# A change to a kernel

A Trainium2 kernel in raw Bass. Each change is traced through the code before it is run; then its result is given, and at the end why.

## The inputs

From the reference program:

~~~python
D_MODEL = 1024
BATCH = 1
SEQ = 256
DEPTH = 2
GRID_W = 64
CTX_LEN = 256
HEAD_DIM = 64
A_HEADS = 4
A_VDIM = 2 * HEAD_DIM
A_WIDTH = A_HEADS * A_VDIM
B_HEADS = 8
B_KV_HEADS = 2
B_REP = B_HEADS // B_KV_HEADS
B_WIDTH = B_HEADS * HEAD_DIM
A_Q_COLS = A_HEADS * 2 * HEAD_DIM
A_K_COLS = A_HEADS * 2 * HEAD_DIM
A_V_COLS = A_WIDTH
B_Q_COLS = B_HEADS * HEAD_DIM
B_K_COLS = B_KV_HEADS * HEAD_DIM
B_V_COLS = B_KV_HEADS * HEAD_DIM
IN_COLS = A_Q_COLS + A_K_COLS + A_V_COLS + B_Q_COLS + B_K_COLS + B_V_COLS
IN_SPLITS = (A_Q_COLS,
             A_Q_COLS + A_K_COLS,
             A_Q_COLS + A_K_COLS + A_V_COLS,
             A_Q_COLS + A_K_COLS + A_V_COLS + B_Q_COLS,
             A_Q_COLS + A_K_COLS + A_V_COLS + B_Q_COLS + B_K_COLS)
MIX_WIDTH = A_WIDTH + B_WIDTH
CONV_WIDTH = 3
MLP_HIDDEN = 4 * D_MODEL
ROPE_THETA = 10000.0
ROPE_FREQS = HEAD_DIM // 4
Q_BLOCK = 128
N_EVEN = (DEPTH + 1) // 2
N_ODD = DEPTH // 2
N_MOD = 6
EPS = 1e-6
DEPTH_2 = 1
def setup_inputs(seed=0):
    out = dict(first_inputs(seed))
    for name, value in second_inputs(seed + 1).items():
        if name != "x":
            out[name + "_2"] = value
    return out
def setup_inputs(seed=0):
    import zlib
    import numpy as np
    out = dict(_drawn_inputs(seed))
    spreads = {}
    factors = {'diff_lambda': 8.0,
     'diff_subln_g': 8.0,
     'q_norm_g': 8.0,
     'k_norm_g': 8.0,
     'conv_b': 8.0,
     'moba_q_gain_2': 5.832,
     'moba_k_gain_2': 4.59,
     'ffn_norm_g_2': 8.0,
     'peer_w_q_2': 3.982,
     'peer_sub_keys_2': 3.956,
     'peer_u_2': 4.364,
     'peer_v_2': 3.966}
    for name, (base, spread) in spreads.items():
        noise = np.random.default_rng([zlib.crc32(name.encode()), seed]).standard_normal(out[name].shape)
        drawn = base * np.exp(spread * noise) if base else spread * noise
        out[name] = __import__('jax').numpy.asarray(drawn.astype(out[name].dtype))
    for name, factor in factors.items():
        out[name] = (out[name] * factor).astype(out[name].dtype)
    return out
~~~

## The kernel

This version passes the check below. Parts that the changes do not touch are left out, as marked.

~~~python
from contextlib import ExitStack, contextmanager
import numpy as np
import concourse.bass as bass
from concourse import mybir
F32 = mybir.dt.float32
F32R = mybir.dt.float32r
U32 = mybir.dt.uint32
ALU = mybir.AluOpType
ACT = mybir.ActivationFunctionType
AX_X = mybir.AxisListType.X
P = 128
T = 256
# ... lines 13 to 23 left out
TOPK = 16
HID_TILES = 4 * D // P
MASKED = -1e30
TAKEN = -3.0e38
FIRST_GATED = 44
GROUPS = T // 4
HOT_BANKS = 3
GATED_UNITS = N_EXP - FIRST_GATED
ADA_UNITS = 48
EARLY_ADA = 8
ASIDE = 2 * ADA_UNITS - 2 * EARLY_ADA
SCALE_DVE = (0, 1, 2, 3, 4)
SCALE_POOL = (5, 6, 7)
SCALE_LOADS = (0, 5, 1, 6, 2, 3, 7, 4)
PROJ_TILES = [(0, 0), (0, 1), (1, 0), (1, 1), (2, 0), None, (3, 0), (3, 1), (4, 0), (4, 1)]
FRONT_PROJ = len(PROJ_TILES)
N_PROJ = 18
ASIDE_SLOTS = 3
ASIDE_PER_PROJ = [0, 1, 1, 2, 2, 2, 2, 2, 2, 2]
ASIDE_PER_MAP = [2, 1] * 8
ASIDE_FRONT = sum(ASIDE_PER_PROJ)
ASIDE_MLP = 24
PAIRED = 16
ASIDE_FROM = 8
def aside_after(n):
    return range(sum(ASIDE_PER_PROJ[:n]), sum(ASIDE_PER_PROJ[:n + 1]))
def aside_at_map(m):
    return range(ASIDE_FRONT + sum(ASIDE_PER_MAP[:m]), ASIDE_FRONT + sum(ASIDE_PER_MAP[:m + 1]))
def tile_done(n):
    here, after = PROJ_TILES[n], (PROJ_TILES + [None])[n + 1]
    if here is None or (after is not None and after[0] == here[0]):
        return None
    return here[0]
STAGES = [("ada0", EARLY_ADA), ("proj", N_PROJ), ("attn_out", 8), ("mlp0", 64),
          ("conv_in", 24), ("conv_out", 8), ("mlp1", 64), ("in2_qk", 16), ("in2_v", 8), ("in2_gates", 28),
          ("ret_out", 8), ("moba_out", 4), ("out2", 8), ("peer_q", 16), ("peer_keys", 2),
          ("peer_u", N_EXP), ("peer_v", N_EXP)]
FIRST_UNIT = {}
N_UNITS = 0
for _name, _n in STAGES:
    FIRST_UNIT[_name] = N_UNITS
    N_UNITS += _n
LATE_V = FIRST_UNIT["in2_gates"] + 8
def gate_at(n):
    return FIRST_UNIT["in2_gates"] + (n if n < 8 else n + 4)
PROJ_UNIT = [FIRST_UNIT["proj"] + _n for _n in range(N_PROJ)]
SPLIT_STAGES = ("attn_out", "mlp0", "conv_in", "conv_out", "mlp1",
                "in2_qk", "in2_v", "in2_gates", "ret_out", "moba_out", "out2", "peer_q", "peer_u", "peer_v")
IS_SPLIT = [_name in SPLIT_STAGES for _name, _n in STAGES for _ in range(_n)]
SPLIT_NO = np.cumsum(IS_SPLIT).tolist()
SPLIT_IN_SLOT = [sum(IS_SPLIT[v] for v in range(_u % RING, _u + 1, RING)) for _u in range(N_UNITS)]
PARAM = {}
N_PARAM = 0
for _name, _n in (("c", 16), ("ada_b0", 48), ("ada_b1", 48), ("ln_g", 32), ("ln_b", 32), ("mix_g", 8),
                  ("ffn_g", 8), ("conv_w", 24), ("conv_b", 8), ("subln_g", 1), ("qn_g", 1), ("kn_g", 1),
                  ("mq_g", 1), ("mk_g", 1)):
    PARAM[_name] = N_PARAM
    N_PARAM += _n
CONST = {}
N_CONST = 0
for _name, _n in (("ident", P), ("mean_64", P), ("mean_128", P), ("rot_2d", P), ("rot_1d", P),
                  ("iota", P), ("iota16", TOPK), ("flip", P), ("cos_2d", T), ("sin_2d", T), ("cos_1d", T), ("sin_1d", T)):
    CONST[_name] = N_CONST
    N_CONST += _n
DIST = 384
DEC = 384
SH1, SC1, G1, SH2, SC2, G2 = range(0, 48, 8)
ASIDE_ORDER = [(0, at + k) for at in (G1, SH2, SC2, G2) for k in range(8)]
ASIDE_ORDER += [(1, at + k) for at in (SH1, SC1, G1, SH2, SC2, G2) for k in range(8)]
PAIRED_FROM = ASIDE_FRONT + 8
ASIDE_DONE = sum(ASIDE_PER_MAP) + ASIDE_FRONT
def column_of(k):
    return ASIDE_ORDER[k if k < PAIRED_FROM else k + PAIRED]
def paired_column(k):
    return ASIDE_ORDER[PAIRED_FROM + k]
MIX_ORDER = (4, 5, 6, 7, 0, 1, 2, 3)
MIX_TILES_AT = {4: 1, 5: 2, 6: 3, 7: 4, 0: 5, 1: 5, 2: 6, 3: 6}
TURN_ORDER = (0, 1, 4, 5, 2, 3, 6, 7)
FIRST_ORDER = (0, 4, 1, 5, 2, 6, 3, 7)
TURN_BANKS = (6, 7, 0, 1)
# ... lines 104 to 110 stand in the diff
    return 4 * min(GROUPS, -(-4 * (k + 1) // 5))
EARLY_BANKS = (4, 5)
B_MAPS = 2 * 8
MAPS = B_MAPS + 2 * 4
A_BANKS = (2, 3, 7, 0, 1)
def single_bank(j, i):
    return A_BANKS[(2 * j + i) % len(A_BANKS)]
def rotation_bank(t):
    return 6 if t <= 3 else 2
def filler_bank(f):
    return (3, 7)[f % 2]
class Count:
    def __init__(self):
        self.n, self.i, self.per = 0, None, 0
    def add(self, k=1):
        self.n += k
        return self.now()
    def now(self):
        return self.n if self.i is None else self.i * self.per + self.n
@contextmanager
def rolled(eng, trips, counts):
    was = {c: c.n for c, _ in counts}
    with eng.Fori(0, trips) as i:
        for c, per in counts:
            c.i, c.per = i, per
        yield i
        for c, per in counts:
            assert c.n - was[c] == per, (c.n, was[c], per)
    for c, per in counts:
        c.i, c.n = None, was[c] + per * trips
def build(nc, stream, x_t, x_rows, ctx_t, params, consts, decay, lam_in, rel_bias, onehot, dist_mask, scale_w, aside_w, c_rows, ln_rows,
          bias_rows, gate_cols, out):
    with ExitStack() as ctx:
        at = {}
        def sb(name, shape, dt=F32):
            t = ctx.enter_context(nc.sbuf_tensor(name, shape, dt))
            at[name] = nc.sbuf_base - 4 * int(np.prod(shape[1:]))
            return t
        def rounded(name, like, shape, skip=0):
            return nc.alloc_sbuf_tensor_at(name, shape, F32R, offset=at[like] + 4 * skip)
        def sem(name):
            return ctx.enter_context(nc.semaphore(name))
        ring = sb("ring", [P, RING, UNIT])
        ring_hi = sb("ring_hi", [P, RING, UNIT], F32R)
        arena = sb("arena", [P, N_EXP * T])
        late = sb("late", [P, 4096])
        resid = sb("resid", [P, 2, D])
        h = sb("h", [P, KC, T])
        par = sb("par", [P, N_PARAM])
        cst = sb("cst", [P, N_CONST])
        mod = [sb(f"mod{l}", [P, 48, 2]) for l in range(2)]
        cact = sb("cact", [P, KC, 2])
        small = sb("small", [P, 160])
        gate_hi = sb("gate_hi", [P, T])
        gate_lo = sb("gate_lo", [P, T])
        ring_lo = rounded("ring_lo", "ring", [P, RING, UNIT])
        arena_r = rounded("arena_r", "arena", [P, 21504])
        late_r = rounded("late_r", "late", [P, 2048])
        h_lo = rounded("h_lo", "h", [P, KC, T])
        gate_r = rounded("gate_r", "gate_lo", [P, T])
        e_pair = rounded("e_pair", "late", [P, 4, 2 * T], 2048)
        hot1_hi = [rounded("hot1_hi_a", "late", [P, 4, P], 2048), rounded("hot1_hi_b", "cst", [P, 4, P], CONST["cos_2d"])]
        hot1_lo = [rounded("hot1_lo_a", "late", [P, 4, P], 2560), rounded("hot1_lo_b", "cst", [P, 4, P], CONST["cos_1d"])]
        hot2 = [rounded("hot2_a", "late", [P, 4, P], 3072), rounded("hot2_b", "cst", [P, 4, P], CONST["mean_64"])]
        def param(name, k=0, n=1):
            a = PARAM[name] + k
            return par[:, a:a + n]
        def const(name, n=P):
            return cst[:, CONST[name]:CONST[name] + n]
        def area(at, *shape):
            size = int(np.prod(shape))
            a = arena[:, at:at + size]
            if len(shape) == 2:
                a = a.rearrange("p (a b) -> p a b", b=shape[1])
            if len(shape) == 3:
                a = a.rearrange("p (a b c) -> p a b c", b=shape[1], c=shape[2])
            return a
        g_rows = [area(19456, 2, D), area(25600, 2, D)]
        ln_at = [area(21504, 2, D), area(27648, 2, D)]
        xn = area(23552, 2, D)
# ... lines 191 to 199 left out
        rstd = area(30720, 2, 512)
        h_hi_1 = arena_r[:, 10752:12800].rearrange("p (a b) -> p a b", a=KC)
        h_hi_2 = arena_r[:, 19456:21504].rearrange("p (a b) -> p a b", a=KC)
        h_hi_3 = late_r[:, :].rearrange("p (a b) -> p a b", a=KC)
        hid_hi = arena_r[:, 12800:13824].rearrange("p (a b) -> p a b", a=4)
        hid_lo = arena_r[:, 13824:14848].rearrange("p (a b) -> p a b", a=4)
        mix_hi = late_r[:, :].rearrange("p (a b) -> p a b", a=KC)
        mix_lo = arena_r[:, 17408:19456].rearrange("p (a b) -> p a b", a=KC)
        conv_hi = arena_r[:, 2048:4096].rearrange("p (a b) -> p a b", a=KC)
        conv_lo = arena_r[:, 8208:10256].rearrange("p (a b) -> p a b", a=KC)
        ret_hi = arena_r[:, 0:2048].rearrange("p (a b) -> p a b", a=KC)
        ret_lo = arena_r[:, 16384:18432].rearrange("p (a b) -> p a b", a=KC)
        att_hi = arena_r[:, 13312:14336].rearrange("p (a b) -> p a b", a=4)
        att_lo = arena_r[:, 18432:19456].rearrange("p (a b) -> p a b", a=4)
        merged_hi = arena_r[:, 19456:21504].rearrange("p (a b) -> p a b", a=KC)
        merged_lo = arena_r[:, 10240:12288].rearrange("p (a b) -> p a b", a=KC)
        hcat = area(0, KC, 2 * T)
        zq = area(4096, 8, T)
        zk = area(6144, 5, 2 * T)
        av = area(8704, 4, 512)
        bv = area(10752, 4, P)
        pexp = area(11264, 4, 512)
        attn = area(13312, 2, 512)
        attn_t = area(14336, 2, 4, T)
        o_a = area(16384, 4, T)
        conv_z = area(0, 24, T)
        conv_u = area(6144, KC, T + 2)
        zz = area(0, 40, T)
        rv = area(10240, 2, D)
        mv = area(12288, 2, 512)
        dec = area(13312, 8, DEC)
        ret = area(16384, 8, T)
        sdec = area(31744, 2, DEC)
        m_attn = area(28672, 2, T)
        m_attn_t = area(11264, 2, 2, T)
        y_a = area(2048, KC, T)
        qp = area(0, 16, T)
        act_e = area(0, N_EXP, T)
        QUARTER = 3 * N_EXP * T // 4
        sco = area(QUARTER, 2, 16, P)
        cand = area(QUARTER + 4096, 8, TOPK * TOPK)
        early_row = area(14336, EARLY_ADA // 4, 512)
        aside = [area(31744, UNIT), area(25600, UNIT), late[:, 2048:3072]]
        paired = [area(26624, UNIT), resid[:, 0, :], resid[:, 1, :]]
        c_all = area(28672, UNIT)
        cc_all = area(26624, UNIT)
        scale_in = area(4096, 8, UNIT)
        scale_out = {**{k: area(16384 + UNIT * k, UNIT) for k in SCALE_DVE},
                     **{k: area(23552 + UNIT * n, UNIT) for n, k in enumerate(SCALE_POOL)}}
        bias = late[:, 0:2048].rearrange("p (h k) -> p h k", h=8)
        rowbuf = late[:, 3072:3072 + DIST]
        relb = late[:, 3456:3464]
        lamb = late[:, 3464:3720].rearrange("p (a n) -> p a n", a=4)
        lamw = late[:, 3720:3848].rearrange("p (a n) -> p a n", a=2)
        dmask = late[:, 2048:2048 + DIST]
        oneh = late[:, 2432:2432 + DIST]
        e_hi, e_lo = e_pair[:, :, 0:T], e_pair[:, :, T:2 * T]
        i1_t, i2_t = late[:, 3584:3840], late[:, 3840:4096]
        top_v = late[:, 2816:3072].rearrange("p (h c k) -> p h c k", h=8, c=2)
        top_i = late[:, 3072:3328].rearrange("p (h c k) -> p h c k", h=8, c=2)
        top_iu = late[:, 3328:3584].bitcast(U32).rearrange("p (h k) -> p h k", h=16)
        best_v = late[:, 3584:3712].rearrange("p (h k) -> p h k", h=8)
        best_u = late[:, 3712:3840].bitcast(U32)
        pick = late[:, 3968:4096]
        found = [cst[:, CONST["cos_2d"] + 384 * i:CONST["cos_2d"] + 384 * (i + 1)].rearrange("p (a n) -> p a n", a=3) for i in range(2)]
        nmax, sums, inv = small[:, 0:32], small[:, 32:64], small[:, 64:96]
        lam2, nlam, gsub = small[:, 96:98], small[:, 98:99], small[:, 99:100]
        mqg, qng = small[:, 100:101], small[:, 101:102]
        sc1p = small[:, 104:120].rearrange("p (k c) -> p k c", c=2)
        gs, bs = small[:, 120:128], small[:, 128:136]
        mean_var = small[:, 136:140].rearrange("p (t a) -> p t a", t=2)
        neg_mean = mean_var[:, 0, 0:1]
        row_total = small[:, 102:104]
        row_scale, row_shift = small[:, 140:142], small[:, 142:144]
        row_sums, eps_col = small[:, 144:148].rearrange("p (t a) -> p t a", t=2), small[:, 148:149]
        root_shift = small[:, 149:151]
        exps = small[:, 152:160]
        ps = ctx.enter_context(nc.psum_tensor("ps", [P, 8, 512], F32))
        turn_ps = [ps[:, TURN_BANKS[kc // 2], kc % 2 * T:(kc % 2 + 1) * T] for kc in range(KC)]
        iota_ps = ps[:, 3, 0:P]
# ... lines 280 to 286 stand in the diff
        iota16_ps = ps[:, 7, 0:TOPK]
        landed = [sem(f"landed{s}") for s in range(RING)]
        hi_ready = sem("hi_ready")
        lo_ready = [sem(f"lo_ready{s}") for s in range(RING)]
        units_begun = sem("units_begun")
        full = [sem(f"full{b}") for b in range(8)]
        emptied = [sem(f"emptied{b}") for b in range(8)]
        params_in = sem("params_in")
        inputs = sem("inputs")
        bias_in = sem("bias_in")
        cact_ready = sem("cact_ready")
        c_in = [sem(f"c_in{c}") for c in range(2)]
        scale_w_in = [sem(f"scale_w_in{k}") for k in range(8)]
        scale_product = sem("scale_product")
        scale_sum = sem("scale_sum")
        ident_in = sem("ident_in")
        consts_in = sem("consts_in")
        x_in = sem("x_in")
        ctx_in = sem("ctx_in")
        c_all_ready = sem("c_all_ready")
        aside_in = [sem(f"aside_in{k}") for k in range(ASIDE_SLOTS)]
        paired_in = [sem(f"paired_in{k}") for k in range(ASIDE_SLOTS)]
        paired_product = sem("paired_product")
        paired_done = sem("paired_done")
        aside_done = sem("aside_done")
        gate_column = sem("gate_column")
        gate_turned = sem("gate_turned")
        gate_out = [sem(f"gate_out{l}") for l in range(2)]
        sin_ready = sem("sin_ready")
        rstd_ready = sem("rstd_ready")
        h_dve = sem("h_dve")
        h_act = sem("h_act")
        gate_rows_in = [sem(f"gate_rows_in{l}") for l in range(2)]
        x_rows_in = sem("x_rows_in")
        ln_rows_in = [sem(f"ln_rows_in{r}") for r in range(4)]
        tile_ready = sem("tile_ready")
        stat_ready = sem("stat_ready")
        dev_ready = sem("dev_ready")
        scale_ready = sem("scale_ready")
        affine = sem("affine")
        x_ready = sem("x_ready")
        ret_hi_ready = sem("ret_hi_ready")
        ret_lo_ready = sem("ret_lo_ready")
        att_ready = sem("att_ready")
        x_squared = sem("x_squared")
        pool_step = sem("pool_step")
        resid_done = sem("resid_done")
        dve_step = sem("dve_step")
        act_step = sem("act_step")
        squared = sem("squared")
        var_ready = sem("var_ready")
        std_ready = sem("std_ready")
        centred = sem("centred")
        qk_ready = sem("qk_ready")
        nmax_ready = sem("nmax_ready")
        exp_ready = sem("exp_ready")
        attn_ready = sem("attn_ready")
        mix_ready = sem("mix_ready")
        o_ready = sem("o_ready")
        hid_ready = sem("hid_ready")
        hid_hi_ready = sem("hid_hi_ready")
        hid_lo_ready = sem("hid_lo_ready")
        e_hi_ready = sem("e_hi_ready")
        e_lo_ready = sem("e_lo_ready")
        lam_sum = sem("lam_sum")
        mod_cols = sem("mod_cols")
        row_ready = sem("row_ready")
        row_out = sem("row_out")
        dec_in = sem("dec_in")
        block1_done = sem("block1_done")
        sdec_ready = sem("sdec_ready")
        topk_done = sem("topk_done")
        half_found = sem("half_found")
        iota_ready = sem("iota_ready")
        hot_ready = sem("hot_ready")
        unit_gated = sem("unit_gated")
        dve_rows = sem("dve_rows")
        stored = sem("stored")
        gate_exp = sem("gate_exp")
        mark = {}
        def at_trip(i, per, value):
            return value if i is None else i * per + value
        def unit_hi(act, u, i=None):
            s = u % RING
            act.wait_ge(landed[s], at_trip(i, 16 * TRIP // RING, 16 * (u // RING + 1)))
            act.activation(ring_hi[:, s, :], ring[:, s, :], ACT.Copy).then_inc(hi_ready, 1)
        def unit_lo(eng, u, i=None):
            s = u % RING
            eng.wait_ge(hi_ready, at_trip(i, TRIP, SPLIT_NO[u]))
            eng.tensor_tensor(ring_lo[:, s, :], ring[:, s, :], ring_hi[:, s, :],
                              ALU.subtract).then_inc(lo_ready[s], 1)
        block = ctx.enter_context(nc.Block())
        @block.tensor
        def _(pe):
            fills = [Count() for _ in range(8)]
            n_squared = Count()
            def start_fill(b):
                if fills[b].i is not None:
                    assert fills[b].n > 0
                if fills[b].n:
                    pe.wait_ge(emptied[b], fills[b].now())
            def unit(u, i=None):
                s = u % RING
                pe.wait_ge(landed[s], at_trip(i, 16 * TRIP // RING, 16 * (u // RING + 1)))
                return ring[:, s, :]
            def split_unit(u, i=None):
                pe.wait_ge(hi_ready, at_trip(i, TRIP, SPLIT_NO[u]))
                return ring_hi[:, u % RING, :], ring_lo[:, u % RING, :]
            def wait_unit_lo(u, i=None):
                pe.wait_ge(lo_ready[u % RING], at_trip(i, TRIP // RING, SPLIT_IN_SLOT[u]))
            def k_tile(u, rhs, bank, i=None, at=0, done=True):
                w = unit(u, i)
                if at == 0:
                    start_fill(bank)
                for kc in range(KC):
                    r = rhs(kc)
                    n = r.shape[-1]
                    m = pe.matmul(ps[:, bank, at:at + n], w[:, kc * P:(kc + 1) * P], r, start=kc == 0, stop=kc == KC - 1)
                    if kc == 0:
                        m.then_inc(units_begun, 1)
                if done:
                    m.then_inc(full[bank], 1)
                    fills[bank].add()
            def h_tile(u, h_hi, bank, i=None):
                w_hi, w_lo = split_unit(u, i)
                start_fill(bank)
                for w, x in ((w_hi, h_hi), (w_hi, h_lo), (w_lo, h_hi)):
                    if w is w_lo:
                        wait_unit_lo(u, i)
                    for kc in range(KC):
                        begin = w is w_hi and x is h_hi and kc == 0
                        m = pe.matmul(ps[:, bank, 0:T], w[:, kc * P:(kc + 1) * P], x[:, kc, :], start=begin,
                                      stop=w is w_lo and kc == KC - 1)
                        if begin:
# ... lines 421 to 430 stand in the diff
                for part in range(2):
                    for n in range(2):
                        w = split_unit(u + n)[part]
                        b = 4 + n
                        if part == 0:
                            start_fill(b)
                        else:
                            wait_unit_lo(u + n)
                        for kc in FIRST_ORDER:
                            if n == 0 and part == 0:
                                pe.wait_ge(h_dve if kc < 4 else h_act, 2 + 4 * r + kc % 4 + 1)
                            m = pe.matmul(ps[:, b, 0:T], w[:, kc * P:(kc + 1) * P], h_hi[:, kc, :],
                                          start=part == 0 and kc == 0, stop=False)
                            if n == 0 and part == 0 and kc == 0:
                                m.then_inc(units_begun, 1)
                for b in (0, 6, 7, 1):
                    pe.wait_ge(emptied[b], fills[b].now())
                for n in range(2):
                    w_hi, _ = split_unit(u + n)
                    for kc in range(KC):
                        m = pe.matmul(ps[:, 4 + n, 0:T], w_hi[:, kc * P:(kc + 1) * P], h_lo[:, kc, :], start=False,
                                      stop=kc == KC - 1)
                        if n == 1 and kc == 0:
                            m.then_inc(units_begun, 1)
                    m.then_inc(full[4 + n], 1)
                    fills[4 + n].add()
            def rows_product(w, x, tt, halves=(0, 1), start=False, stop=False, begin=False):
                for half in halves:
                    b = 2 * tt + half
                    m = pe.matmul(ps[:, b, :], x[:, tt * P:(tt + 1) * P], w[:, half * 512:(half + 1) * 512], start=start,
                                  stop=stop, skip_group_check=True)
                    if begin and half == halves[0]:
                        m.then_inc(units_begun, 1)
                    if stop:
                        m.then_inc(full[b], 1)
            def rows_unit(u, x_hi, x_lo, wait_hi, wait_lo, i=None, first=False):
                w_hi, w_lo = split_unit(u, i)
                wait_hi()
                rows_product(w_hi, x_hi, 0, start=first, begin=True)
                rows_product(w_hi, x_hi, 1, start=first)
                wait_lo()
                rows_product(w_hi, x_lo, 1)
                rows_product(w_hi, x_lo, 0)
                wait_unit_lo(u, i)
                rows_product(w_lo, x_hi, 0)
                rows_product(w_lo, x_hi, 1)
            def rows_group(u, x_his, x_los, waits_hi, waits_lo):
                for k in range(GROUP):
                    w_hi, w_lo = split_unit(u + k)
                    waits_hi[k]()
                    rows_product(w_hi, x_his[k], 0, begin=k == 0)
                    waits_lo[k]()
                    rows_product(w_hi, x_los[k], 0)
                    wait_unit_lo(u + k)
                    rows_product(w_lo, x_his[k], 0, stop=k == GROUP - 1)
                pieces = [(0, (0, 1)), (1, (0,)), (2, (0,)), (3, (0,)), (1, (1,)), (2, (1,)), (3, (1,))]
                for k, halves in pieces:
                    w_hi, w_lo = split_unit(u + k)
                    begin = (k, halves[0]) in ((1, 0), (2, 1), (3, 1))
                    rows_product(w_hi, x_his[k], 1, halves, begin=begin)
                    rows_product(w_hi, x_los[k], 1, halves)
                    rows_product(w_lo, x_his[k], 1, halves, stop=k == GROUP - 1)
                for b in range(4):
                    fills[b].add()
            def turn_rows():
                def turn(tt, order):
                    for kc in order:
                        if tt == 1 and kc % 4 == 0:
                            pe.wait_ge(emptied[2 + kc // 4], rows[2 + kc // 4])
                        b = TURN_BANKS[kc // 2]
                        if kc % 2 == 0:
                            start_fill(b)
                        t = pe.transpose(turn_ps[kc][:, tt * P:(tt + 1) * P], xn[:, tt, kc * P:(kc + 1) * P], const("ident"))
                        if kc % 2 == 1:
                            t.then_inc(full[b], 1)
                            fills[b].add()
                    mark["turned", n_norm.n, tt] = [fills[b].n for b in range(8)]
                rows = [fills[b].n for b in range(4)]
                mark["rows", n_norm.n] = rows
                keep_busy(6, IDLE_PRODUCTS[n_norm.n][0])
                for b in (0, 1):
                    pe.wait_ge(emptied[b], rows[b])
# ... lines 513 to 520 stand in the diff
                start_fill(bank)
                pe.matmul(shape, lhs, rhs, start=True, stop=True).then_inc(full[bank], 1)
                fills[bank].add()
            def bias_row():
                one(7, relb[0:32, 0:8], oneh[0:32, :], ps[0:8, 7, 0:DIST])
            pe.wait_ge(cact_ready, 1)
            def early_rows(g):
                b = EARLY_BANKS[g]
                start_fill(b)
                for k4 in range(4):
                    w = unit(FIRST_UNIT["ada0"] + 4 * g + k4)
                    for k2 in range(2):
                        kc = 2 * k4 + k2
                        m = pe.matmul(ps[0:2, b, :], cact[:, kc, :], w[:, k2 * 512:(k2 + 1) * 512],
                                      start=kc == 0, stop=kc == KC - 1)
                        if k2 == 0:
                            m.then_inc(units_begun, 1)
                m.then_inc(full[b], 1)
                fills[b].add()
            def early_columns(g):
                pe.wait_ge(emptied[EARLY_BANKS[g]], fills[EARLY_BANKS[g]].now())
                b = 6 + g % 2
                start_fill(b)
                for q in range(4):
                    m = pe.matmul(ps[:, b, 2 * q:2 * q + 2], early_row[0:2, g, q * P:(q + 1) * P],
                                  const("ident")[0:2, 0:2], start=True, stop=True)
                m.then_inc(full[b], 1)
                fills[b].add()
            for g in range(EARLY_ADA // 4):
                early_rows(g)
                if g == 0:
                    pe.wait_ge(ident_in, 16)
                else:
                    early_columns(g - 1)
# ... lines 555 to 560 stand in the diff
                pe.wait_ge(sin_ready, t + 1)
                one(b, const("rot_2d"), rope_s[t % 2].rearrange("p a b -> p (a b)")[:, 0:n], ps[:, b, 0:n])
            def head_squares(t):
                pe.wait_ge(squared, n_squared.add())
                if t == 0:
                    start_fill(2)
                for q in range(4):
                    c = 8 * t + 2 * q
                    m = pe.matmul(ps[:, 2, c:c + 2], sq[:, 2 * t + q // 2, (q % 2) * P:(q % 2 + 1) * P],
                                  const("mean_64")[:, 0:P:HEAD], start=True, stop=True)
                if t == 2:
                    m.then_inc(full[2], 1)
                    fills[2].add()
            def spread_roots(t):
                b = (3, 1, 0)[t]
                pe.wait_ge(rstd_ready, 1)
                start_fill(b)
                for q in range(4):
                    c = 8 * t + 2 * q
                    for g in range(2):
                        m = pe.matmul(ps[HEAD * g:HEAD * (g + 1), b, q * P:(q + 1) * P],
                                      rstd[:, 0, c + g:c + g + 1].broadcast_to([P, HEAD]), const("ident"),
                                      start=True, stop=True)
                m.then_inc(full[b], 1)
                fills[b].add()
            def value_tile(u, bank, tts):
                w = unit(u)
                if 0 in tts:
                    start_fill(bank)
                for tt in tts:
                    for kc in range(KC):
                        m = pe.matmul(ps[:, bank, tt * P:(tt + 1) * P], hcat[:, kc, tt * P:(tt + 1) * P],
                                      w[:, kc * P:(kc + 1) * P], start=kc == 0, stop=kc == KC - 1)
                        if tt == 0 and kc == 0:
                            m.then_inc(units_begun, 1)
                if 3 in tts:
                    m.then_inc(full[bank], 1)
                    fills[bank].add()
            def key_tile(u, bank, half):
                w = unit(u)
                if half == 0:
                    start_fill(bank)
                for kc in range(4 * half, 4 * half + 4):
                    m = pe.matmul(ps[:, bank, :], w[:, kc * P:(kc + 1) * P], hcat[:, kc, :], start=kc == 0, stop=kc == KC - 1)
                    if kc == 0:
                        m.then_inc(units_begun, 1)
                if half == 1:
                    m.then_inc(full[bank], 1)
                    fills[bank].add()
            def projections():
                for n, tile in enumerate(PROJ_TILES):
                    if tile is None:
                        value_tile(PROJ_UNIT[n], 7, range(4))
                        rotate(2)
                        head_squares(2)
                        continue
                    t, half = tile
                    pair = t != 2
                    if t == 2:
                        pe.wait_ge(h_dve, 2)
                        pe.wait_ge(h_act, 2)
                    k_tile(PROJ_UNIT[n], lambda kc: hcat[:, kc, T if pair else 0:2 * T], 4 + t % 2, at=T * half,
                           done=tile_done(n) is not None)
                    if tile_done(n) in (1, 2):
                        rotate(t - 1)
                        head_squares(t - 1)
                    if tile_done(n) == 3:
                        for k in range(3):
                            spread_roots(k)
                    if tile_done(n) == 4:
                        rotate(3)
            def filler_half(m):
                f, half = divmod(m, 2)
                u = PROJ_UNIT[FRONT_PROJ + f]
                if f < 4:
                    key_tile(u, filler_bank(f), half)
                else:
                    value_tile(u, filler_bank(f), (2 * half, 2 * half + 1))
            def h_v_unit(u, k4, h_hi, b0):
                if k4 == 0:
# ... lines 641 to 664 left out
            def attention(n_maps, scores, keys_of, at_t, values, early=None, late_part=None):
                for m in range(n_maps + 2):
# ... lines 667 to 674 left out
                    if 1 <= m <= n_maps:
# ... lines 676 to 679 left out
                        for kt in range(keys_of(k)):
                            t = pe.transpose(ps[:, b, kt * P:(kt + 1) * P], at_t(k, kt), const("ident"))
# ... lines 682 to 719 left out
            def turn_gates(l):
                pe.wait_ge(gate_column, l + 1)
                start_fill(2)
                for k, at_col in enumerate((G1, G2)):
                    m = pe.transpose(ps[0:KC, 2, k * P:(k + 1) * P], mod[l][:, at_col:at_col + KC, 0], const("ident"))
                m.then_inc(full[2], 1)
                fills[2].add()
            def head_o_squares(f):
                pe.wait_ge(squared, n_squared.add())
                start_fill(6)
                for q in range(4):
                    m = pe.matmul(ps[:, 6, q:q + 1], sq[:, 2 * f + q // 2, (q % 2) * P:(q % 2 + 1) * P], const("mean_128", 1),
# ... lines 732 to 734 left out
            def spread_o_roots(f):
                pe.wait_ge(rstd_ready, 2 + f)
                start_fill(6)
                for q in range(4):
                    t = pe.matmul(ps[:, 6, q * P:(q + 1) * P], rstd[:, 1 - f, q:q + 1].broadcast_to([P, P]),
                                  const("ident"), start=True, stop=True)
                t.then_inc(full[6], 1)
                fills[6].add()
            for m in range(MAPS + 3):
                if m == 2:
                    keep_busy(6, 3)
                if m >= MAPS and m % 2 == 0:
                    keep_busy(3, 2 if m == MAPS else 1)
# ... lines 748 to 770 left out
                if 2 <= m < MAPS + 2:
# ... lines 772 to 774 left out
                    for kt in range(4):
                        t = pe.transpose(ps[:, b, kt * P:(kt + 1) * P], attn[:, m % 2, kt * P:(kt + 1) * P],
                                         const("ident"))
# ... lines 778 to 784 left out
            def parts_tile(parts, x_hi, x_lo, col, bank, u, begin):
                w_hi, w_lo = parts
                start_fill(bank)
                n_kc = x_hi.shape[1]
# ... lines 789 to 873 left out
            def spread_columns(f, group, heads):
# ... lines 875 to 877 left out
                for q in range(4):
                    for g in range(heads):
                        c = heads * (4 * f + q) + g
                        r = slice(P // heads * g, P // heads * (g + 1))
                        m = pe.matmul(ps[r, b, q * P:(q + 1) * P], rstd[:, group % 2, c:c + 1].broadcast_to([P, P // heads]),
                                      const("ident"), start=True, stop=True)
                m.then_inc(full[b], 1)
                fills[b].add()
            mean_columns(const("mean_64")[:, 0:P:HEAD], 2)
            for f in range(4):
                b = 7 - f % 2
                one(b, const("rot_1d"), zz[:, 2 * f:2 * f + 2, :], ps[:, b, :])
# ... lines 890 to 917 left out
            for f in range(4):
                one(6 + f % 2, const("mean_128"), ret[:, 2 * f:2 * f + 2, :], ps[:, 6 + f % 2, :])
# ... lines 920 to 922 left out
            mean_columns(const("mean_128", 1), 1)
# ... lines 924 to 931 left out
            def scores_m(m):
# ... lines 933 to 941 left out
                pe.matmul(ps[:, b, 0:nk], const("flip"), bias[:, hd, T - nk:T], start=False,
# ... lines 943 to 999 left out
            for a in range(3):
                start_fill(6 + a % 2)
                for tt in range(2):
                    m = pe.transpose(ps[:, 6 + a % 2, tt * P:(tt + 1) * P], found[tt][:, a, :], const("ident"))
# ... lines 1004 to 1055 left out
        def _(act):
# ... lines 1057 to 1075 left out
            act.dma_start(cst[:, 0:P], consts[:, 0:P]).then_inc(ident_in, 16)
# ... lines 1077 to 1093 left out
            act.dma_start(cst[:, P:], consts[:, P:]).then_inc(consts_in, 16)
# ... lines 1095 to 1110 left out
            def on_all(rows, k):
                return bass.AP(rows.tensor, rows.offset + k * D, [[0, P], [1, D]])
# ... lines 1113 to 1230 left out
            n_norm, n_stat, n_scale, n_square = Count(), Count(), Count(), Count()
# ... lines 1232 to 1242 left out
            def deviation(tt):
                act.wait_ge(stat_ready, n_stat.add())
                if tt == 0:
                    for half in range(2):
                        square_sum(0, half, bias=neg_mean)
                    root_of_sums(0, dev_ps[0])
                else:
                    act.activation(dev_ps[1], mean_var[:, 1, 1:2], ACT.Sqrt, bias=eps_col).then_inc(dev_ready, 1)
# ... lines 1251 to 1258 left out
            def norm_to_h(scale, bias_, h_hi, u_next, rms=False):
                r = n_norm.n
# ... lines 1261 to 1318 left out
                n_norm.add()
# ... lines 1320 to 1496 left out
        def _(dve):
# ... lines 1498 to 1506 left out
            def spread(a, n):
                return a.unsqueeze(1).broadcast_to([P, n, a.shape[-1]])
# ... lines 1509 to 1569 left out
            def rope(b, zs, n, cos, sin):
                filled(b)
                ra, rb = rope_a[:, 0:n, :], rope_b[:, 0:n, :]
                dve.tensor_tensor(ra, ps[:, b, 0:n * T].rearrange("p (a b) -> p a b", a=n), spread(const(sin, T), n),
                                  ALU.mult).then_inc(emptied[b], 1)
                step(dve.tensor_tensor(rb, zs, spread(const(cos, T), n), ALU.mult))
# ... lines 1576 to 1600 left out
            def rope_products(t):
# ... lines 1602 to 1613 left out
                cos, sin = spread(const("cos_2d", T), n), spread(const("sin_2d", T), n)
# ... lines 1615 to 1629 left out
            def rope_sum(t):
# ... lines 1631 to 1634 left out
                n = z_t.shape[1]
# ... lines 1636 to 1806 left out
            n_cent, n_norm, n_dev, n_x = Count(), Count(), Count(), Count()
# ... lines 1808 to 1835 left out
            def scale_of_row(tt, shifted=True, signal=True):
                dve.wait_ge(dev_ready, n_dev.add())
                src = dev_ps if shifted or not signal else root_ps
# ... lines 1839 to 1857 left out
            def high_parts_of_row0(scale, bias_, h_hi, first):
                full_at = mark["turned", n_norm.n, 0]
# ... lines 1860 to 1866 left out
            def to_h(scale, bias_, h_hi):
                r = n_norm.n
# ... lines 1869 to 1894 left out
                n_norm.add()
# ... lines 1896 to 2167 left out
            step(dve.tensor_copy(iota16_ps, const("iota16", TOPK)))
# ... lines 2169 to 2233 left out
            dve.tensor_copy(iota_ps, const("iota")).then_inc(iota_ready, 1)
# ... lines 2235 to 2291 left out
        def _(pool):
# ... lines 2293 to 2307 left out
            def residual(r):
                after = mark["rows", r]
# ... lines 2310 to 2396 left out
def _constants():
    c = np.zeros((P, N_CONST), np.float32)
    def put(name, a):
        c[:, CONST[name]:CONST[name] + a.shape[1]] = a
    put("ident", np.eye(P))
# ... lines 2402 to 2443 left out
def _units(a):
# ... lines 2445 to 2452 left out
    def rows(w):
# ... lines 2454 to 2465 left out
    return [
        wide(a["ada_w"][0])[:EARLY_ADA], proj,
        rows(np.concatenate([wo[:512], wo_b]))[list(MIX_ORDER)], *mlp(a["mlp_w1"][0], a["mlp_w2"][0]),
        np.stack([tiles(gate_c), tiles(xv), tiles(gate_b)], axis=1).reshape(-1, P, UNIT), rows(a["conv_w_out"][0]), *mlp(a["mlp_w1"][1], a["mlp_w2"][1]),
# ... lines 2470 to 2472 left out
        rows(a["w_out_2"][0]), tiles(a["peer_w_q_2"][0]),
# ... lines 2474 to 2490 left out
def kernel(**inputs):
# ... lines 2492 to 2515 left out
    args = [nc.dram_tensor(n, v.shape, F32, kind="ExternalInput").ap() for n, v in arrays.items()]
# ... lines 2517 to 2523 left out
~~~

## The check

Each version is built for the chip and then run in the instruction-level simulator with its race detector on. The run must end, and the outputs must be finite and agree with the reference within bounds. A version can fail by a data race, a semaphore race, a deadlock, NaN or inf, wrong values, a read of memory that it has not written, or a refusal by the build. The simulator fills memory that was never written with NaN and refuses most reads of bytes that still belong to an earlier tile.

## Change 1, to the kernel above

~~~diff
--- before.py
+++ after.py
@@ -104,7 +104,7 @@
 ACT_TILES, RMS_ACT_TILES = 6, 4
 GROUP = 4
 TAIL = 2
-IDLE_PRODUCTS = ((2, 0), (2, 0), (2, 0), (8, 2), (0, 2))
+IDLE_PRODUCTS = ((2, 2), (2, 2), (2, 2), (8, 2), (0, 2))
 def groups_before(k):
     return range(-(-4 * k // 5), min(GROUPS, -(-4 * (k + 1) // 5)))
 def tokens_gated(k):
@@ -280,7 +280,7 @@
         bn = ps[:, 4, 384:408].rearrange("p (t a b) -> p t a b", t=2, a=2)
         mean_ps = ps[:, 4, 412:416].rearrange("p (t a) -> p t a", t=2)
         neg_mean_ps = mean_ps[:, 0, 0:1]
-        dev_ps = [ps[:, 5, 408:409], ps[:, 5, 409:410]]
+        dev_ps = [ps[:, 5, 408:409], small[:, 151:152]]
         root_ps = [ps[:, 7, 0:1], ps[:, 4, 410:411]]
         hot = ps[:, 0:4, :].rearrange("p b (n a) -> p (b n) a", a=TOPK)
         pick_u = ps[:, 7, P:2 * P].bitcast(U32)
@@ -421,10 +421,10 @@
                             m.then_inc(units_begun, 1)
                 m.then_inc(full[bank], 1)
                 fills[bank].add()
-            def keep_busy(bank, n):
+            def keep_busy(bank, n, rows=cst[:, 0:512]):
                 start_fill(bank)
                 for _ in range(n):
-                    pe.matmul(ps[:, bank, :], const("ident"), cst[:, 0:512], start=True, stop=True)
+                    pe.matmul(ps[:, bank, 0:rows.shape[-1]], const("ident"), rows, start=True, stop=True)
             n_norm = Count()
             def first_tiles(u, h_hi):
                 r = n_norm.n - 1
@@ -513,8 +513,7 @@
                 turn(0, range(KC))
                 if n_norm.n == 3:
                     pe.wait_ge(x_ready, 3)
-                if n_norm.n >= 3:
-                    keep_busy(5, IDLE_PRODUCTS[n_norm.n][1])
+                keep_busy(5, IDLE_PRODUCTS[n_norm.n][1])
                 turn(1, TURN_ORDER)
                 n_norm.add()
             def one(bank, lhs, rhs, shape):
@@ -555,6 +554,7 @@
             early_columns(EARLY_ADA // 4 - 1)
             pe.wait_ge(inputs, 16 * 4)
             bias_row()
+            keep_busy(3, 5, late[:, 3464:3720])
             def rotate(t):
                 n = 512 if t in (0, 1, 3, 4) else T
                 b = rotation_bank(t)
~~~

### Trace

1. The hunks in order.
- `IDLE_PRODUCTS`: the second entry for norms 0, 1, 2 goes from 0 to 2.
- `dev_ps[1]` moves from PSUM `ps[:, 5, 409:410]` to SBUF `small[:, 151:152]`; `dev_ps[0]` stays at bank 5, column 408.
- `keep_busy` gains `rows`, default `cst[:, 0:512]`; output `ps[:, bank, 0:rows.shape[-1]]`.
- `turn_rows`: `keep_busy(5, ...)` now runs for norms 0, 1, 2 too; touches bank 5, `emptied[5]`.
- `keep_busy(3, 5, late[:, 3464:3720])` added after `bias_row()`; touches bank 3 columns 0:256, `lamb`, `cst`.

2. The default argument. `cst[:, 0:512]` is evaluated when `keep_busy` is defined, inside `build`, where `cst` exists. `rows.shape[-1]` is 512, so the output is the full bank as before. Old calls emit the same matmuls.

3. `small[:, 151:152]`. `root_shift` is 149:151, `exps` is 152:160, so column 151 is free. ACT writes it: `act.activation(dev_ps[1], mean_var[:, 1, 1:2], ACT.Sqrt, bias=eps_col).then_inc(dev_ready, 1)`. DVE reads after `dve.wait_ge(dev_ready, n_dev.add())`. Written before read, fp32 SBUF, legal for both engines. The reading instruction is left out. The overwrite at the next norm sits behind `act.wait_ge(stat_ready, ...)`, the same wait as for the PSUM column.

4. The new call on bank 3. `start_fill(3)`: the printed fills so far are banks 4, 5 (`early_rows`), 6, 7 (`early_columns`) and 7 (`bias_row`), so `fills[3].n` is 0 and no wait is emitted. Operands: `ident` [128,128] fp32, moving [128,256] fp32, output [128,256] within one bank. `ident` is covered by `pe.wait_ge(ident_in, 16)`.
Is `late[:, 3464:3720]` written? It is exactly `lamb`, four rows of 64. `pe.wait_ge(inputs, 16 * 4)` stands before it and counts four DMAs; `bias_row` uses `relb` and `oneh` behind it. The DMA lines are left out, so whether `lamb` is one of the four, on all 128 partitions, is not printed. Other readers of `lamb` only read; products go to `lamw` at 3720:3848, outside the range. The next printed write to bank 3 is `spread_roots(0)` on PE with `start=True`. The Trainium skill, page "PSUM — Partial Sum Buffer", states that matmuls start and complete in program order, which orders these writes.

5. The new fillers on bank 5, norms 0 to 2. Two matmuls write `ps[:, 5, 0:512]` on all partitions. That includes column 408, `dev_ps[0]`. Does the filler collide with ACT's write of it in `deviation(0)` (`root_of_sums(0, dev_ps[0])`) or DVE's read in `scale_of_row(0)`?
PE order: `keep_busy(6, 2)`, waits `emptied[0]`, `emptied[1]` at `rows[b]`, `turn(0, range(KC))`, the filler, `turn(1, TURN_ORDER)`. `turn(0)` transposes `xn[:, 0, ...]`, and its only printed guards are the waits on `emptied[0]` and `emptied[1]`. So those increments have to mark `xn[:, 0]` as written, as `emptied[2 + kc // 4]` does for `xn[:, 1]`. The normalised row 0 depends on the scale computed from `dev_ps[0]`. The chain is ACT write of 408, `dev_ready`, DVE read, `xn[:, 0]`, `emptied[0/1]`, PE wait, filler. The producer lines are left out; the printed waits fit that chain.

6. Row 1. The wait on `emptied[2]` comes inside `turn(1)`, after the filler, so row 1's statistics can be in flight while bank 5 is written. Its accesses to small columns: `dev_ps[1]`, now in SBUF; `mean_ps` and `bn` in bank 4. None is in bank 5. The old column 409 would have been overwritten; the second hunk removes that overlap.

7. The next norm's write to column 408. Norm 0 filler against norm 1 `deviation(0)`: ACT waits on `stat_ready`, which follows rows that PE fills later (`full[b]`), so the filler has completed. Likewise for norms 1 to 2 and 2 to 3.

8. Earlier contents of bank 5. `start_fill(5)` waits `emptied[5] >= fills[5].now()`. `fills[5]` is at least 1 from `early_rows(1)`, and each fill has had `full[5]` raised earlier in PE order. Can the wait hang? `first_tiles` starts bank 5 shortly after with `start_fill(b)` at an unchanged count, and earlier attention, MLP or projection contents must be drained to form the rows already waited on. `keep_busy` adds no fill, so ACT and DVE counts do not shift. No open accumulation group is in bank 5: `first_tiles` begins with `start=part == 0 and kc == 0`, and `FIRST_ORDER` starts at 0.

9. The read of `cst[:, 0:512]` spans `ident`, `mean_64`, `mean_128`, `rot_2d`. `hot2_b` aliases `mean_64` only in the final expert stage, after norm 2. `keep_busy(6, ...)` reads the same bytes just before on the same engine, and `consts_in` data was consumed long before.

10. Weighing. No printed line shows a certain fault. The possible ones, in order met: `lamb` read without an order or on unwritten partitions, closed by `pe.wait_ge(inputs, 16 * 4)` if its DMA is among the four; then the filler over column 408, the riskiest new access, closed by `pe.wait_ge(emptied[b], rows[b])`. The forecast is a pass, with a race as the remaining risk.

Verdict before the run: it passes the check (chance of passing: 77 in 100).

### Result

The version passed the check. It also gave the right result on a Trainium2 chip.

## Why change 1 passed

A near version failed with a data race:

~~~text
PsumBankConflict: PSUM bank conflict (core 0): Activation WRITE(ps) and the earlier DVE WRITE(ps) both use PSUM bank 4, partitions 0-31, and nothing orders them: the earlier instruction is DVE instruction #257 and engine Activation is only synchronized with DVE instructions through #256.
Prior Instruction I-12055 : DVE BNStatsAggregate out=[dt.float32@ps_set+2462:[[4096, 128], [1, 2]]] in=[dt.float32@ps_set+2444:[[4096, 128], [1, 12]]]  update:S[dve_step]++1
[cut]
~~~

From that version to this one:

~~~diff
--- before.py
+++ after.py
@@ -281,5 +281,5 @@
         mean_ps = ps[:, 4, 412:416].rearrange("p (t a) -> p t a", t=2)
         neg_mean_ps = mean_ps[:, 0, 0:1]
-        dev_ps = [ps[:, 5, 408:409], ps[:, 4, 411:412]]
+        dev_ps = [ps[:, 5, 408:409], small[:, 151:152]]
         root_ps = [ps[:, 7, 0:1], ps[:, 4, 410:411]]
         hot = ps[:, 0:4, :].rearrange("p b (n a) -> p (b n) a", a=TOPK)
~~~

The riskiest place was `dev_ps[1]`. The bank 5 filler now runs for norms 0 to 2, ahead of `turn(1, TURN_ORDER)` and its wait on `emptied[2 + kc // 4]`, so row 1's deviation was moved out of bank 5. The line that keeps it right is `dev_ps = [ps[:, 5, 408:409], small[:, 151:152]]`.

The near version used `ps[:, 4, 411:412]`. The prior instruction, I-12055 `BNStatsAggregate`, writes at 2462 = 4 × 512 + 414, which is `mean_ps` row 1. The message as printed does not name the ACT instruction; the one line that differs moves only `dev_ps[1]`, so it is a write of `dev_ps[1]`, in the printed code `act.activation(dev_ps[1], ...)`. Its wait `act.wait_ge(stat_ready, n_stat.add())` covered DVE only through #256; the aggregate is #257. Columns 411 and 414:416 are disjoint.

The deciding rule comes from the Trainium skill, page "PSUM — Partial Sum Buffer": two engines on one bank and quadrant collide even at different columns. The message agrees.

The aggregate and the activation also stand in the passing version, where the activation writes SBUF column 151, free between `root_shift` (149:151) and `exps` (152:160). Before the change it wrote bank 5, away from bank 4. No run shown here leaves column 409 in bank 5 under the filler of norms 0 to 2.

The trace in hindsight. Step 6 decided it, with step 3: row 1's statistics can overlap the filler, and `dev_ps[1]` left PSUM. No step's conclusion is shown false, but one detail of step 5 is: the waits on `emptied[0]` and `emptied[1]` are not the only printed guards of `turn(0)`, since `start_fill(b)` inside `turn` also waits on `emptied[6]` and `emptied[7]`. Step 10 ranked column 408 as the riskiest access; the near run points at `dev_ps[1]`, and step 6, which did list row 1's accesses by bank, gave the overwriting of column 409 as the harm and not a collision on a shared bank.

Steps 3, 4, 5 and 7 rested on left-out lines: the reader of column 151, the `lamb` DMA, the producers of `emptied[0]` and `emptied[1]`, the chain into `stat_ready`. The simulator pass settles both open doubts for the check: `late[:, 3464:3720]` is written and ordered before its read, and the filler is ordered against column 408.

To carry over. When a small statistic is moved to make room for new matmuls on its PSUM bank, check the new place by bank and quadrant, not by column: list every other engine's access to that bank and confirm that the writer's wait covers those before its write, and that those after it are ordered behind it. A free fp32 SBUF column raises no bank question.
